# A change to a kernel

A Trainium2 kernel in Tile. Each change is traced through the code before it is run; then its result is given, and at the end why.

## The inputs

From the reference program:

~~~python
D_MODEL = 1024
BATCH = 1
SEQ = 256
DEPTH = 2
GDN_HEADS = D_MODEL // 256
GDN_DK = 128
GDN_DV = 128
GDN_CONV = 4
GDN_CHUNK = 64
MOBA_HEADS = D_MODEL // 128
MOBA_DH = 64
MOBA_BLOCK = 256
MOBA_TOPK = 3
MOBA_QCHUNK = 32
ROPE_DIMS = MOBA_DH // 4
ROPE_THETA = 500000.0
GDN_QK_W = GDN_HEADS * GDN_DK
GDN_V_W = GDN_HEADS * GDN_DV
MOBA_W = MOBA_HEADS * MOBA_DH
D_MIX = GDN_V_W + MOBA_W
IN_SPLITS = (GDN_QK_W, GDN_QK_W, GDN_V_W, GDN_HEADS, GDN_HEADS, GDN_V_W, MOBA_W, MOBA_W, MOBA_W)
N_IN = sum(IN_SPLITS)
D_FF = 256 * ((8 * D_MODEL // 3 + 255) // 256)
FFN_CONV = 3
DEEPNORM_ALPHA = (2 * DEPTH) ** 0.25
DEEPNORM_BETA = (8 * DEPTH) ** -0.25
LN_EPS = 1e-5
NORM_EPS = 1e-6
GRID_W = 64
CTX_LEN = 256
N_MIXERS = 2
RET_HEADS = 4
RET_QK_DIM = D_MODEL // RET_HEADS
RET_V_DIM = 2 * D_MODEL // RET_HEADS
RET_CHUNK = 128
NAT_HEAD_DIM = 32
NAT_HEADS = D_MODEL // NAT_HEAD_DIM
NAT_WIN_ROWS = 8
NAT_WIN_COLS = 16
MLP_HIDDEN = 4 * D_MODEL
ROPE_BASE = 10000.0
def setup_inputs(seed=0):
    out = dict(first_inputs(seed))
    for name, value in second_inputs(seed + 1).items():
        if name != "x":
            out[name + "_2"] = value
    return out
def setup_inputs(seed=0):
    import zlib
    import numpy as np
    out = dict(_drawn_inputs(seed))
    spreads = {}
    factors = {'gdn_norm_g': 8.0, 'ffn_conv_b': 8.0, 'ada_b_2': 3.209, 'nat_rpb_2': 64.0}
    for name, (base, spread) in spreads.items():
        noise = np.random.default_rng([zlib.crc32(name.encode()), seed]).standard_normal(out[name].shape)
        drawn = base * np.exp(spread * noise) if base else spread * noise
        out[name] = jnp.asarray(drawn.astype(out[name].dtype))
    for name, factor in factors.items():
        out[name] = (out[name] * factor).astype(out[name].dtype)
    return out
~~~

## The kernel

This version passes the check below. Parts that the changes do not touch are left out, as marked.

~~~python
from contextlib import ExitStack
import itertools
import numpy as np
import concourse.bass as bass
import concourse.tile as tile
from concourse import mybir
F32 = mybir.dt.float32
F32R = mybir.dt.float32r
AF = mybir.ActivationFunctionType
ALU = mybir.AluOpType
PSUM = bass.MemoryType.PSUM
P = 128
T = 256
D = 1024
KT = 8
FF = 2816
ALPHA = 4.0 ** 0.25
NEG = -1.0e30
ZF = True
ORDER = "0aq1bkfv"
def f32(t):
    return t.bitcast(F32)
class K:
    def __init__(self, ctx, tc, a):
        self.ctx, self.tc, self.nc, self.a = ctx, tc, tc.nc, a
        self.uid = 0
        self.cp = ctx.enter_context(tc.tile_pool(name="cp", bufs=1))
        self.wbufs = 5
        self.wp = ctx.enter_context(tc.tile_pool(name="wp", bufs=self.wbufs))
        self.xp = ctx.enter_context(tc.tile_pool(name="xp", bufs=1))
        self.lp = ctx.enter_context(tc.tile_pool(name="lp", bufs=1))
        self.pp = ctx.enter_context(tc.tile_pool(name="pp", bufs=1, space=PSUM))
        self.route("A")
        self.todo, self.loaded, self.units, self.every, self.ada_pool = [], [], 0, 6, None
        self.rows = []
        self.pre, self.early, self.between = [], [], []
        self.act_set, self.act_load, self.act_group = None, None, []
    def act(self, out, src, func, **kw):
        tc = self.tc
        name = "silu_and_others" if func == AF.Silu else "natural_log_exp_and_others"
        order = mybir.DependencyInfo(mybir.DependencyClass.NoSync, mybir.DependencyReason.DATA)
        if name != self.act_set:
            load = self.nc.scalar.preload_act_table_set(name).ins
            for i in self.act_group:
                tc.add_manual_dep(load, i.name, order, reason="table")
            self.act_set, self.act_load, self.act_group = name, load, []
        i = self.nc.scalar.activation(out, src, func, **kw).ins
        tc.add_manual_dep(i, self.act_load.name, order, reason="table")
        self.act_group.append(i)
    def pace(self):
        self.units += 1
        if self.units > 4 and self.pre:
            self.pre.pop(0)()
        if self.ada_pool and self.units % self.every == 0:
            if len(self.loaded) == 4:
                self.loaded.pop(0)()
            if self.todo:
                self.todo.pop(0)()
        if self.rows:
            self.rows.pop(0)()
    def fill(self):
        while self.loaded:
            self.loaded.pop(0)()
    def nm(self, s):
        self.uid += 1
        return f"{s}_{self.uid}"
    def const(self, name, shape, pool=None):
        t = (pool or self.cp).tile(list(shape), F32, name=self.nm(name), tag=name)
        self.pre.append(lambda: self.nc.sync.dma_start(t, self.a[name]))
        return t
    def bank(self, tag):
        return self.pp.tile([P, 512], F32, name=self.nm("ps" + tag), tag=tag, bufs=dict(A=2, B=3, M=2, D=1)[tag])
    def route(self, tags):
        self.turns = itertools.cycle(tags)
    def psa(self):
        return self.bank(next(self.turns))
    def psb(self):
        return self.bank("B")
    def psm(self):
        return self.bank("M")
    def wunit(self, src, k, c):
        nc, wp = self.nc, self.wp
        n = k * c
        self.pace()
        cut = 2 if self.early else 1
        raw = self.early.pop(0) if self.early else self.load(src, k, n)
        v = lambda t: t[:, :n].rearrange("p (k c) -> p k c", k=k)
        h = wp.tile([P, 1024], F32R, name=self.nm("wh"), tag="wh", bufs=self.wbufs)
        l = wp.tile([P, 1024], F32R, name=self.nm("wl"), tag="wl", bufs=self.wbufs)
        for i in range(cut):
            s = slice(n // cut * i, n // cut * (i + 1))
            self.split(h[:, s], l[:, s], raw[:, s])
        return v(h), v(l)
    def load(self, src, k, n):
        raw = self.wp.tile([P, 1024], F32, name=self.nm("wr"), tag="wr", bufs=4)
        self.nc.sync.dma_start(raw[:, :n].rearrange("p (k c) -> p k c", k=k), src)
        return raw
    def split(self, h, l, src):
        self.nc.scalar.activation(h, src, AF.Copy)
        self.nc.vector.tensor_tensor(l, src, f32(h), op=ALU.subtract)
    def mm_cm(self, tiles, xh, xl, ks, first=True, last=True):
        mm = self.nc.tensor.matmul
        nk = len(ks)
        for i in range(nk + 1):
            if i < nk:
                for wh, wl, ps, s, e in tiles:
                    mm(ps, wh(ks[i][0]), xh(ks[i][1]), start=first and s and i == 0, stop=False)
                    mm(ps, wl(ks[i][0]), xh(ks[i][1]), start=False, stop=False)
            if i > 0:
                for wh, wl, ps, s, e in tiles:
                    mm(ps, wh(ks[i - 1][0]), xl(ks[i - 1][1]), start=False, stop=last and e and i == nk)
    def gemm(self, groups, nk, xh, xl, w0=0, apart=False):
        for k0 in range(0, nk, 4):
            kk = min(4, nk - k0)
            tiles = []
            for w, c0, outs in groups:
                m = len(outs)
                src = w[(w0 + k0) * P:(w0 + k0 + kk) * P, c0:c0 + m * P].rearrange("(k p) c -> p k c", p=P)
                h, l = self.wunit(src, kk, m * P)
                for i, (ps, s, e) in enumerate(outs):
                    tiles.append((lambda k, h=h, i=i: h[:, k, i * P:(i + 1) * P],
                                  lambda k, l=l, i=i: l[:, k, i * P:(i + 1) * P], ps, s, e))
            fl = dict(first=k0 == 0, last=k0 + kk == nk)
            ks = [(k, k0 + k) for k in range(kk)]
            if apart and fl["last"]:
                for t in tiles:
                    self.mm_cm([t], xh, xl, ks, **fl)
            else:
                self.mm_cm(tiles, xh, xl, ks, **fl)
    def banks(self, m, ntok):
        outs = []
        per = 512 // ntok
        for i in range(m):
            if i % per == 0:
                b = self.psa()
            outs.append((b[:, (i % per) * ntok:(i % per + 1) * ntok], i % per == 0, i % per == per - 1 or i == m - 1))
        return outs
    def proj_cm(self, w, col0, ntiles, xh, xl, consume, ntok=T, nk=KT, w0=0):
        for j in range(0, ntiles, 2):
            outs = self.banks(2, ntok)
            self.gemm([(w, col0 + j * P, outs)], nk, xh, xl, w0=w0, apart=j + 2 == ntiles)
            for i in range(2):
                consume(j + i, outs[i][0])
    def proj_parts(self, w, cols, xh, xl, parts, nk=KT, w0=0):
        units = {}
        for c0 in cols:
            for k0 in range(0, nk, 4):
                src = w[(w0 + k0) * P:(w0 + k0 + 4) * P, c0:c0 + 2 * P].rearrange("(k p) c -> p k c", p=P)
                units[c0, k0] = self.wunit(src, 4, 2 * P)
        for sl, consume, after in parts:
            for n, c0 in enumerate(cols):
                if n == 1 and self.between:
                    self.between.pop(0)()
                outs = self.banks(2, T)
                for k0 in range(0, nk, 4):
                    h, l = units[c0, k0]
                    tiles = [(lambda k, i=i: h[:, k, i * P:(i + 1) * P], lambda k, i=i: l[:, k, i * P:(i + 1) * P], *outs[i])
                             for i in range(2)]
                    self.mm_cm(tiles, lambda k: xh(k)[:, sl], lambda k: xl(k)[:, sl], [(k, k0 + k) for k in range(4)],
                               first=k0 == 0, last=k0 + 4 == nk)
                for i in range(2):
                    consume(c0 // P + i, outs[i][0])
            if after:
                after()
    def proj_tm(self, w, col0, xh, xl, consume, tts):
        mm = self.nc.tensor.matmul
        ps = [self.psa() for i in range(len(tts))]
        def part(u, h, l, i0, i1):
            for i in range(i0, i1):
                ts = slice(tts[i] * P, (tts[i] + 1) * P)
                for k in range(2):
                    kk = 2 * u + k
                    mm(ps[i], xh[:, kk, ts], h[:, k], start=kk == 0, stop=False)
                    mm(ps[i], xh[:, kk, ts], l[:, k], start=False, stop=False)
                    mm(ps[i], xl[:, kk, ts], h[:, k], start=False, stop=kk == KT - 1)
        n = len(tts) // 2 if self.between else len(tts)
        units = []
        for u in range(4):
            units.append(self.wunit(w[2 * u * P:(2 * u + 2) * P, col0:col0 + 512].rearrange("(k p) c -> p k c", p=P), 2, 512))
            part(u, *units[u], 0, n)
            if u == 1 and self.between:
                self.between.pop(0)()
        if n < len(tts):
            for u in range(4):
                part(u, *units[u], n, len(tts))
        for i, t in enumerate(tts):
            consume(t, ps[i])
    def proj_tm2(self, w, col0, xh, xl, consume):
        mm = self.nc.tensor.matmul
        units = [self.wunit(w[k0 * P:(k0 + 4) * P, col0:col0 + 256].rearrange("(k p) c -> p k c", p=P), 4, 256) for k0 in (0, 4)]
        def half(i):
            ps = self.psa()
            for k in range(KT):
                h, l = units[k // 4]
                for t in range(2):
                    o = ps[:, T * t:T * t + T]
                    ts = slice((2 * i + t) * P, (2 * i + t + 1) * P)
                    mm(o, xh[:, k, ts], h[:, k % 4], start=k == 0 and t == 0, stop=False)
                    mm(o, xh[:, k, ts], l[:, k % 4], start=False, stop=False)
                    mm(o, xl[:, k, ts], h[:, k % 4], start=False, stop=k == KT - 1 and t == 1)
            for t in range(2):
                consume(2 * i + t, ps[:, T * t:T * t + T])
        return half
    def ln_begin(self, s):
        pool = self.l2 if s else self.lp
        r1 = pool.tile([P, T], F32, name=self.nm("r1"), tag="r1" + s)
        r2 = pool.tile([P, T], F32, name=self.nm("r2"), tag="r2" + s)
        return [r1, r2, None]
    def ln_add(self, st, r, n):
# ... lines 210 to 215 left out
        sq = self.lp.tile([P, T], F32, name=self.nm("sq"), tag="sq", bufs=3)
# ... lines 217 to 222 left out
    def ln_stats(self, st, scale_ones, eps, keep):
        nc = self.nc
        ps = self.psb()
# ... lines 226 to 228 left out
        rstd = self.lp.tile([P, T], F32, name=self.nm("rstd"), tag="rstd")
        m2 = self.lp.tile([P, T], F32, name=self.nm("m2"), tag="sq", bufs=3)
        nc.scalar.activation(m2, mean, AF.Square)
        if keep:
            m = self.lp.tile([P, T], F32, name=self.nm("mean"), tag="sq", bufs=3)
# ... lines 234 to 238 left out
    def rsqrt(self, out, src, eps):
        nc = self.nc
        self.act(out, src, AF.Ln, bias=eps)
        self.act(out, out, AF.Exp, scale=-0.5)
    def consts1(self):
        self.ident = self.const("ident", (P, P))
        self.ut = self.const("ut", (P, P))
        self.ones = self.cp.tile([P, P], F32, name="ones")
        self.nc.vector.memset(self.ones, 1.0)
        self.onesd = self.cp.tile([P, P], F32, name="onesd")
        self.onesv = self.cp.tile([P, P], F32, name="onesv")
        self.nc.vector.memset(self.onesd, 1.0 / D)
        self.nc.vector.memset(self.onesv, 1.0 / P)
        self.eps5 = self.cp.tile([P, 1], F32, name="eps5")
        self.eps6 = self.cp.tile([P, 1], F32, name="eps6")
        self.nc.vector.memset(self.eps5, 1e-5)
        self.nc.vector.memset(self.eps6, 1e-6)
    def ada_begin(self):
        nc, a = self.nc, self.a
        cc = self.const("cc", (P, 2 * KT))
        self.pk2 = self.const("pk2", (P, 72))
        self.adab = self.const("adab", (P, 96))
        self.sc32 = self.cp.tile([P, KT, 32], F32, name="sc32")
        nc.vector.memset(self.sc32, 0.0)
        self.mod = self.cp.tile([P, 2, 2, 48], F32, name="mod")
        def begin():
            self.act(self.sc32[:, :, 0:2], cc.rearrange("p (k m) -> p k m", m=2), AF.Silu)
        self.pre.append(begin)
        self.todo = [lambda g=g, k=k: self.ada_load(0, g, k) for g in range(3) for k in range(KT)]
    def ada_rows(self, pool):
        nc, V = self.nc, self.nc.vector
        sc = pool.tile([P, 2, D], F32, name="scb")
        def begin():
            nc.sync.dma_start(sc, self.a["ccb"])
            self.act(sc, sc, AF.Silu)
        def row(j):
            raw = pool.tile([P, D], F32, name=self.nm("at"), tag="at", bufs=3)
            nc.sync.dma_start(raw, self.a["ada_t1"][j * P:(j + 1) * P])
            for m in range(2):
                pr = pool.tile([P, D], F32, name=self.nm("apr"), tag="apr")
                V.tensor_tensor_reduce(out=pr, in0=raw, in1=sc[:, m], scale=1.0, scalar=0.0,
                                       op0=ALU.mult, op1=ALU.add, accum_out=self.mod[:, 1, m, j:j + 1])
        def end():
            for m in range(2):
                V.tensor_tensor(self.mod[:, 1, m], self.mod[:, 1, m], self.adab[:, 48:96], op=ALU.add)
            for q in (8, 32):
                V.tensor_scalar(self.mod[:, 1, :, q:q + 8], self.mod[:, 1, :, q:q + 8], 1.0, None, op0=ALU.add)
        self.rows = [lambda: None] * 8 + [begin] + [lambda j=j: row(j) for j in range(48)] + [end]
    def ada_load(self, i, g, k):
        raws = []
        for q in range(2):
            raw = self.ada_pool.tile([P, 1024], F32, name=self.nm("ar"), tag="ar", bufs=8)
            c0 = g * 2048 + q * 1024
            self.nc.sync.dma_start(raw, self.a["ada_w"][k * P:(k + 1) * P, c0:c0 + 1024])
            raws.append(raw)
        self.loaded.append(lambda: self.ada_step(i, g, k, raws))
    def ada_step(self, i, g, k, raws):
        nc = self.nc
        if k == 0:
            self.ada_ps = self.bank("D")
        for jj in range(4):
            raw = raws[jj // 2][:, 512 * (jj % 2):512 * (jj % 2) + 512]
            nc.tensor.matmul(self.ada_ps[32 * jj:32 * jj + 32], self.sc32[:, k], raw, start=k == 0, stop=k == KT - 1)
        if k == KT - 1:
            rows = raws[0][:, :512]
            nc.scalar.activation(rows, self.ada_ps, AF.Copy)
            pt = self.bank("D")
            for b in range(4):
                nc.tensor.transpose(pt[:, b * P:(b + 1) * P], rows[:, b * P:(b + 1) * P], self.ident)
            v = pt.rearrange("p (b j m) -> p b j m", b=4, j=4)
            for m in range(2):
                ab = self.adab[:, 48 * i + 16 * g:48 * i + 16 * g + 16].rearrange("p (j b) -> p b j", j=4)
# ... lines 311 to 315 left out
    def mods(self, i, m):
        return [self.mod[:, i, m, 8 * q:8 * q + 8] for q in range(6)]
    def block1(self, stop):
        nc, tc, a = self.nc, self.tc, self.a
        self.x2 = self.xp.tile([P, KT, 2 * T], F32, name="x2")
        self.xh2 = self.xp.tile([P, KT, 2 * T], F32R, name="xh2")
        self.xl2 = self.xp.tile([P, KT, 2 * T], F32R, name="xl2")
        self.x, self.xh, self.xl = (t[:, :, T:] for t in (self.x2, self.xh2, self.xl2))
        def xpart(k):
            nc.sync.dma_start(self.x[:, k:k + 2], a["xT"][k * P:(k + 2) * P].rearrange("(k p) t -> p k t", p=P))
            self.split(self.xh[:, k:k + 2], self.xl[:, k:k + 2], self.x[:, k:k + 2])
        for k in (0, 4):
            xpart(k)
            raw = self.wp.tile([P, 1024], F32, name=self.nm("wr"), tag="wr", bufs=4)
# ... lines 330 to 334 left out
        with ExitStack() as es:
            self.c1 = es.enter_context(tc.tile_pool(name="c1", bufs=1))
# ... lines 337 to 344 left out
    def hybrid(self, L, final):
        nc, tc, a = self.nc, self.tc, self.a
        pk = self.c1.tile([P, 265], F32, name=self.nm("pk"), tag="pk")
# ... lines 348 to 352 left out
        with tc.tile_pool(name=self.nm("mx"), bufs=1) as mp:
            self.mixer(L, mp)
        with tc.tile_pool(name=self.nm("aw"), bufs=1) as self.ada_pool:
            self.out_proj(L)
            with tc.tile_pool(name=self.nm("ff"), bufs=1) as fp:
                self.ffn(L, fp, final)
        self.ada_pool = None
    def mixer(self, L, mp):
# ... lines 361 to 363 left out
        t_ = lambda shape, name, **kw: mp.tile(list(shape), F32, name=self.nm(name), tag=name, **kw)
        t2 = lambda name: mp.tile([P, 4, P], F32, name=self.nm(name), tag="t2", bufs=5)
        t1 = lambda name: mp.tile([P, T], F32, name=self.nm(name), tag="t1", bufs=6)
        V, S, G, PE = nc.vector, nc.scalar, nc.gpsimd, nc.tensor
        self.route("A")
        mixh, mixl = self.xh2[:, :, :T], self.xl2[:, :, :T]
        X = (lambda k: xh[:, k, :], lambda k: xl[:, k, :])
        M = (lambda k: mixh[:, k, :], lambda k: mixl[:, k, :])
        qk = mp.tile([P, 4, 2, T], F32, name=self.nm("qk"), tag="b8")
        vT = mp.tile([P, 4, T], F32, name=self.nm("vT"), tag="a4")
        def conv(n, ps):
            cw = pk["cw"][:, n, :]
            y = t1("cy")
            S.activation(y, ps, AF.Copy, scale=cw[:, 3:4])
            for j in (2, 1, 0):
                s = 3 - j
                V.scalar_tensor_tensor(y[:, s:], ps[:, :T - s], cw[:, j:j + 1], y[:, s:], op0=ALU.mult, op1=ALU.add)
            dst = qk[:, n, 0] if n < 4 else qk[:, n - 4, 1] if n < 8 else vT[:, n - 8]
            self.act(dst, y, AF.Silu)
# ... lines 383 to 386 left out
        def gates():
            self.proj_cm(w, 1544, 4, *X, lambda n, ps: self.act(zT[:, n], ps, AF.Silu))
# ... lines 389 to 391 left out
        wabh = mp.tile([P, KT, 8], F32R, name=self.nm("wabh"), tag="wabh")
        wabl = mp.tile([P, KT, 8], F32R, name=self.nm("wabl"), tag="wabl")
# ... lines 394 to 398 left out
        S.activation(lg, pab[:8, :T], AF.Copy)
        pt = self.psb()
        for c in range(2):
            PE.transpose(pt[:, c * 8:c * 8 + 8], lg[:, c * P:(c + 1) * P], self.ident[:8, :8])
        ptv = pt[:, :16].rearrange("p (c m) -> p c m", m=8)
        sp = t_((P, 2, 4), "sp")
        e1 = t_((P, 2, 4), "e1")
# ... lines 406 to 447 left out
            V.tensor_tensor(qk[:, h, 1], qk[:, h, 1], rn[:, T:], op=ALU.mult)
        DT = [t2("DT") for c in range(2)]
        ATT = [t_((P, 4, P), f"ATT{c}") for c in range(2)]
        INV, ITC, ac = [[t_((P, 4, 32), f"{n}{c}") for c in range(2)] for n in ("INV", "ITC", "ac")]
        LO = [t_((P, 4, 64), f"LO{c}") for c in range(2)]
        blocks = [slice(32 * b, 32 * b + 32) for b in range(4)]
        INT = [t_((P, 4, P), f"INT{c}") for c in range(2)]
        for c in range(2):
            G.memset(LO[c], 0.0)
            G.memset(INT[c], 0.0)
        vb = [t_((P, 4, P), f"vb{c}") for c in range(2)]
        at = [t_((P, 4, P), f"at{c}") for c in range(2)]
        def amask(c, s):
            am = t_((P, 4, 32), "am", bufs=4)
            (V if s < 2 else G).tensor_tensor(am, ac[c], c1["mts"][:, s:s + 1, :].broadcast_to([P, 4, 32]), op=ALU.mult)
            return am
        kbe = t_((P, 4, P), "kbe")
        kde = t_((P, 4, P), "kde")
        qde = t_((P, 4, P), "qde")
        v3 = lambda ps: ps.rearrange("p (h t) -> p h t", h=4)
        v4 = lambda ps: ps[:, :P].rearrange("p (h t) -> p h t", h=4)
        def prepare(c):
            ts = slice(c * P, (c + 1) * P)
            gb, bb = self.psb(), self.psb()
            for h in range(4):
                PE.matmul(gb[:, h * P:(h + 1) * P], gg[:, c, h:h + 1].broadcast_to([P, P]), self.ut, start=True, stop=True)
                PE.matmul(bb[:, h * P:(h + 1) * P], beta[:, c, h:h + 1].broadcast_to([P, P]), self.ident, start=True, stop=True)
            if c == 1:
                self.act(qde, v3(gb), AF.Exp)
                V.tensor_tensor(qde, qde, qk[:, :, 0, ts], op=ALU.mult)
            for h in range(4):
                V.scalar_tensor_tensor(DT[c][:, h], gb[:, h * P:(h + 1) * P], gc[:, c, h:h + 1], c1["dmask"], op0=ALU.subtract, op1=ALU.add)
            self.act(DT[c], DT[c], AF.Exp)
            kb = t2("kb")
            V.tensor_tensor(kb, v3(bb), qk[:, :, 1, ts], op=ALU.mult)
            p1, p2, p3, p4 = self.psb(), self.psb(), self.psb(), self.psb()
            for h in range(4):
                hs = slice(h * P, (h + 1) * P)
                PE.matmul(p1[:, hs], qk[:, h, 1, ts], kb[:, h], start=True, stop=True)
                PE.matmul(p2[:, hs], qk[:, h, 1, ts], qk[:, h, 0, ts], start=True, stop=True)
            V.tensor_tensor(at[c], v3(p1), DT[c], op=ALU.mult)
            V.tensor_tensor(ATT[c], v3(p2), DT[c], op=ALU.mult)
            for h in range(4):
                hs = slice(h * P, (h + 1) * P)
                PE.transpose(p3[:, hs], qk[:, h, 1, ts], self.ident)
                PE.transpose(p4[:, hs], vT[:, h, ts], self.ident)
            for h in range(4):
                hs = slice(h * P, (h + 1) * P)
                if c == 0:
                    V.tensor_scalar(kde[:, h], p3[:, hs], kds[:, h:h + 1], None, op0=ALU.mult)
                else:
                    V.tensor_scalar(kbe[:, h], p3[:, hs], bege[:, h:h + 1], None, op0=ALU.mult)
                V.tensor_scalar(vb[c][:, h], p4[:, hs], beta[:, c, h:h + 1], None, op0=ALU.mult)
            for b in blocks:
                S.activation(ac[c][b], at[c][b, :, b], AF.Copy)
            V.tensor_tensor(ITC[c], c1["mts"][:, 5:6, :].broadcast_to([P, 4, 32]), amask(c, 0), op=ALU.subtract)
            V.transpose(INV[c].rearrange("p h t -> p (h t)"), ITC[c].rearrange("p h t -> p (h t)"))
        def each(ps, lhsT, rhs, pairs=tuple((b, b) for b in blocks)):
            for h in range(4):
                for k, m in pairs:
                    PE.matmul(ps[m, 32 * h:32 * h + 32], lhsT(k, m, h), rhs[k, h], start=True, stop=True)
        b0, b1, b2, b3 = blocks
        lo, up = slice(0, 64), slice(64, P)
        def inverse(c):
            for s in range(1, 5):
                pz, px = self.psb(), self.psb()
                am = amask(c, s)
                each(pz, lambda k, m, h: am[k, h], INV[c])
                zs = t_((P, 4, 32), "zs", bufs=2)
                S.activation(zs, v4(pz), AF.Copy)
                each(px, lambda k, m, h: ITC[c][k, h], zs)
                V.tensor_tensor(INV[c], INV[c], v4(px), op=ALU.subtract)
                V.transpose(ITC[c].rearrange("p h t -> p (h t)"), INV[c].rearrange("p h t -> p (h t)"))
            pz, px, pq = self.psb(), self.psb(), self.psb()
            each(pz, lambda k, m, h: at[c][k, h, m], INV[c], ((b0, b1), (b2, b3)))
            zs = t_((P, 4, 32), "zs", bufs=2)
            for b in (b1, b3):
                S.activation(zs[b], v4(pz)[b], AF.Copy)
            each(px, lambda k, m, h: zs[k, h], ITC[c], ((b1, b0), (b3, b2)))
            each(pq, lambda k, m, h: ITC[c][k, h], zs, ((b1, b1),))
            for i, b in enumerate(blocks):
                V.tensor_copy(INT[c][b, :, b], ITC[c][b])
                if i < 2:
                    V.tensor_copy(LO[c][b, :, b], INV[c][b])
            S.activation(LO[c][b1, :, b0], v4(pq)[b1], AF.Copy, scale=-1.0)
            for k, m in ((b0, b1), (b2, b3)):
                S.activation(INT[c][k, :, m], v4(px)[k], AF.Copy, scale=-1.0)
            pz, px = self.psb(), self.psb()
            zs = t_((P, 4, 64), "zs6", bufs=2)
            for h in range(4):
                PE.matmul(pz[up, 64 * h:64 * h + 64], at[c][lo, h, up], LO[c][lo, h, :], start=True, stop=True)
            S.activation(zs[up], pz[up, :T].rearrange("p (h t) -> p h t", h=4), AF.Copy)
            for h in range(4):
                PE.matmul(px[lo, 64 * h:64 * h + 64], zs[up, h], INT[c][up, h, up], start=True, stop=True)
            S.activation(INT[c][lo, :, up], px[lo, :T].rearrange("p (h t) -> p h t", h=4), AF.Copy, scale=-1.0)
        def finish(c, po):
            ts = slice(c * P, (c + 1) * P)
            o = t_((P, 4, P), f"at{c}")
            S.activation(o, v3(po), AF.Copy)
            sq = t2("sqo")
            S.activation(sq, o, AF.Square)
            pn = self.psb()
            PE.matmul(pn, self.onesv, sq.rearrange("p h t -> p (h t)"), start=True, stop=True)
            rn = t2("rno")
            self.rsqrt(rn, v3(pn), self.eps6)
            V.scalar_tensor_tensor(o, o, pk["ng"], rn, op0=ALU.mult, op1=ALU.mult)
            V.tensor_tensor(o, o, zT[:, :, ts], op=ALU.mult)
            self.split(mixh[:, 0:4, ts], mixl[:, 0:4, ts], o)
        def first():
            inverse(0)
            pu = self.psb()
            for h in range(4):
                PE.matmul(pu[:, h * P:(h + 1) * P], INT[0][:, h], vb[0][:, h], start=True, stop=True)
            u0 = t2("u0")
            V.tensor_copy(u0, v3(pu))
            pS, po0 = self.psb(), self.psb()
            for h in range(4):
                hs = slice(h * P, (h + 1) * P)
                PE.matmul(pS[:, hs], kde[:, h], u0[:, h], start=True, stop=True)
                PE.matmul(po0[:, hs], u0[:, h], ATT[0][:, h], start=True, stop=True)
            st = t2("st")
            V.tensor_copy(st, v3(pS))
            return st, po0
        def second(st):
            inverse(1)
            pw = self.psb()
            for h in range(4):
                PE.matmul(pw[:, h * P:(h + 1) * P], kbe[:, h], INT[1][:, h], start=True, stop=True)
            nw = t2("nw")
            S.activation(nw, v3(pw), AF.Copy, scale=-1.0)
            pv, po1 = self.psb(), self.psb()
            for h in range(4):
                hs = slice(h * P, (h + 1) * P)
                PE.matmul(pv[:, hs], INT[1][:, h], vb[1][:, h], start=True, stop=False)
                PE.matmul(pv[:, hs], nw[:, h], st[:, h], start=False, stop=True)
            vn = t2("vn")
            V.tensor_copy(vn, v3(pv))
            for h in range(4):
                hs = slice(h * P, (h + 1) * P)
                PE.matmul(po1[:, hs], st[:, h], qde[:, h], start=True, stop=False)
                PE.matmul(po1[:, hs], vn[:, h], ATT[1][:, h], start=False, stop=True)
            finish(1, po1)
        qr, kr = self.x2[:, 0:4, :T], self.x2[:, 4:8, :T]
        vm = t_((P, 2, 512), "vm")
        def rope(dst):
            def f(n, ps):
                d = dst[:, n]
                S.activation(d, ps, AF.Copy)
                pr = self.psm()
                PE.matmul(pr[:, :T], c1["roper"], d, start=True, stop=True)
                tm = t1("rt")
                V.tensor_tensor(tm, pr[:, :T], c1["ropes"], op=ALU.mult)
                G.tensor_tensor(d, d, c1["ropec"], op=ALU.mult)
                V.tensor_tensor(d, d, tm, op=ALU.add)
            return f
        for o in ORDER:
            if o == "0": prepare(0)
            elif o == "1": prepare(1)
            elif o == "a": st, po0 = first()
            elif o == "f": finish(0, po0)
            elif o == "b": second(st)
            elif o == "z": gates()
            elif o == "q": self.proj_cm(w, 2056, 4, *X, rope(qr))
            elif o == "k": self.proj_cm(w, 2568, 4, *X, rope(kr))
            elif o == "v": self.proj_tm(w, 3080, xh, xl, lambda t, ps: S.activation(vm[:, t], ps, AF.Copy), (0, 1))
        live = {}
        parts = ((0, P), (P, T))
        def scores(h):
            j, i = divmod(h, 2)
            hp = slice(64 * i, 64 * i + 64)
            ps = self.psm()
            PE.matmul(ps[:, 0:P], qr[hp, j, 0:P], kr[hp, j, 0:P], start=True, stop=True)
            PE.matmul(ps[:, P:P + T], qr[hp, j, P:T], kr[hp, j, :], start=True, stop=True)
            sc = t_((P, 384), "sc", bufs=2)
            mx = t_((P, 2), "mx", bufs=2)
            sm = t_((P, 2), "sm", bufs=2)
            for t, (o, n) in enumerate(parts):
                V.tensor_tensor_reduce(out=sc[:, o:o + n], in0=ps[:, o:o + n], in1=c1["cmask"][:, T - n:],
                                       scale=1.0, scalar=3.0 * NEG, op0=ALU.add, op1=ALU.max, accum_out=mx[:, t:t + 1])
            V.tensor_scalar(mx, mx, -0.125, None, op0=ALU.mult)
            for t, (o, n) in enumerate(parts):
                self.act(sc[:, o:o + n], sc[:, o:o + n], AF.Exp, bias=mx[:, t:t + 1], scale=0.125, accum_out=sm[:, t:t + 1])
            V.reciprocal(sm, sm)
            for t, (o, n) in enumerate(parts):
                V.tensor_scalar(sc[:, o:o + n], sc[:, o:o + n], sm[:, t:t + 1], None, op0=ALU.mult)
            live[h] = sc
        def turn(h):
            j, i = divmod(h, 2)
            sc = live[h]
            pt = self.psm()
            for b in range(3):
                PE.transpose(pt[:, b * P:(b + 1) * P], sc[:, b * P:(b + 1) * P], self.ident)
            pT = t_((P, 384), "pT", bufs=2)
            S.activation(pT, pt[:, :384], AF.Copy)
            live[h] = pT
            if i == 0:
                return
            po = self.psm()
            for i in range(2):
                hp = slice(64 * i, 64 * i + 64)
                vc = slice(j * P + 64 * i, j * P + 64 * i + 64)
                pT = live[2 * j + i]
                PE.matmul(po[hp, 0:P], vm[:, 0, vc], pT[:, 0:P], start=True, stop=True)
                PE.matmul(po[hp, P:T], vm[:, 0, vc], pT[:, P:2 * P], start=True, stop=False)
                PE.matmul(po[hp, P:T], vm[:, 1, vc], pT[:, 2 * P:3 * P], start=False, stop=True)
            self.split(mixh[:, 4 + j], mixl[:, 4 + j], po[:, :T])
        scores(0)
        for h in range(8):
            if h < 7:
                scores(h + 1)
            turn(h)
    def halves(self, w, first, xh, xl, cols, done):
        o = {}
        def half(i, js):
            for j in js:
                if j not in o:
                    o[j] = self.banks(2, T)
                src = w[i * 512:i * 512 + 512, 256 * j:256 * j + 256].rearrange("(k p) c -> p k c", p=P)
                h, l = self.wunit(src, 4, 2 * P)
                tiles = [(lambda k, t=t: h[:, k, t * P:(t + 1) * P], lambda k, t=t: l[:, k, t * P:(t + 1) * P], *o[j][t]) for t in range(2)]
                for ts in (tiles[:1], tiles[1:]) if i != first and j == 3 else (tiles,):
                    self.mm_cm(ts, xh, xl, [(k, 4 * i + k) for k in range(4)], first=i == first, last=i != first)
                if i != first:
                    for t in range(2):
                        done(2 * j + t, o[j][t][0])
        half(first, range(cols))
        def rest():
            half(1 - first, range(cols))
            for j in range(cols, 4):
                half(first, (j,))
                half(1 - first, (j,))
        return rest
    def out_proj(self, L):
        V, pk = self.nc.vector, self.pk
        mixh, mixl = self.xh2[:, :, :T], self.xl2[:, :, :T]
        st_ = self.ln_begin("")
        def done(n, ps):
            V.scalar_tensor_tensor(self.x[:, n], self.x[:, n], ALPHA, ps, op0=ALU.mult, op1=ALU.add)
            self.ln_add(st_, self.x[:, n], n)
        self.route("AM")
        self.halves(self.a["w_out"][L], 1, lambda k: mixh[:, k], lambda k: mixl[:, k], 4, done)()
        self.ln_finish(st_, self.x, self.emit_plain(pk["g1"], pk["b1"]))
    def ln_finish(self, st_, x, emit, last=False):
        nc = self.nc
        mean, rstd = self.ln_stats(st_, self.onesd, self.eps5, last)
        self.fill()
        for n in range(KT):
            (nc.gpsimd if last and n > 4 else nc.vector).tensor_tensor(x[:, n], x[:, n], mean, op=ALU.subtract)
            nc.vector.tensor_tensor(x[:, n], x[:, n], rstd, op=ALU.mult)
            emit(n, x[:, n])
    def emit_plain(self, g, b):
        nc = self.nc
        def f(n, x):
            i = nc.scalar.activation(self.xh[:, n], x, AF.Identity, scale=g[:, n:n + 1], bias=b[:, n:n + 1])
            self.act_group.append(i.ins)
            nc.scalar.activation(x, x, AF.Identity, scale=g[:, n:n + 1], bias=b[:, n:n + 1])
            nc.vector.tensor_tensor(self.xl[:, n], x, f32(self.xh[:, n]), op=ALU.subtract)
        return f
    def emit_mod(self, g, b, sh, sc, xh, xl, keep=True):
        nc = self.nc
        c_ = lambda name: self.lp.tile([P, KT], F32, name=self.nm(name), tag="mc", bufs=12)
        gs, bs, ga, ba = sc, sh, None, None
        if g is not None:
            gs, bs, ga, ba = c_("gs"), c_("bs"), c_("ga"), c_("ba")
            nc.vector.tensor_tensor(gs, g, sc, op=ALU.mult)
            nc.vector.tensor_tensor(bs, b, sc, op=ALU.mult)
            nc.vector.tensor_tensor(bs, bs, sh, op=ALU.add)
            nc.vector.tensor_scalar(ga, g, ALPHA, None, op0=ALU.mult)
            nc.vector.tensor_scalar(ba, b, ALPHA, None, op0=ALU.mult)
        def f(n, x):
            m = self.lp.tile([P, T], F32, name=self.nm("md"), tag="sq", bufs=3)
            i = nc.scalar.activation(xh[:, n], x, AF.Identity, scale=gs[:, n:n + 1], bias=bs[:, n:n + 1])
            self.act_group.append(i.ins)
            nc.scalar.activation(m, x, AF.Identity, scale=gs[:, n:n + 1], bias=bs[:, n:n + 1])
            nc.vector.tensor_tensor(xl[:, n], m, f32(xh[:, n]), op=ALU.subtract)
            if keep:
                if g is not None:
                    nc.gpsimd.tensor_scalar(x, x, ga[:, n:n + 1], ba[:, n:n + 1], op0=ALU.mult, op1=ALU.add)
                else:
                    nc.gpsimd.tensor_scalar(x, x, ALPHA, None, op0=ALU.mult)
        return f
    def emit_last(self, g, b):
        def f(n, x):
            if n in (4, 7):
                (self.nc.gpsimd if n == 4 else self.nc.vector).tensor_scalar(x, x, g[:, n:n + 1], b[:, n:n + 1], op0=ALU.mult, op1=ALU.add)
            else:
                self.nc.scalar.activation(x, x, AF.Identity, scale=g[:, n:n + 1], bias=b[:, n:n + 1])
            if n % 2:
                self.nc.sync.dma_start(self.out[(n - 1) * P:(n + 1) * P].rearrange("(k p) t -> p k t", p=P), self.x[:, n - 1:n + 1])
        return f
    def context(self):
        em = self.emit_mod(None, None, *self.mods(0, 1)[:2], self.xh2[:, :, :T], self.xl2[:, :, :T])
        self.nc.sync.dma_start(self.x2[:, :, :T], self.a["ctxT"].rearrange("(k p) t -> p k t", p=P))
        for n in range(KT):
            em(n, self.x2[:, n, :T])
    def ffn(self, L, fp, final):
        nc, a, pk = self.nc, self.a, self.pk
        V, S = nc.vector, nc.scalar
        w = a["w_up"][L]
        hh = fp.tile([P, 22, T], F32R, name=self.nm("hh"), tag="hh")
        hl = fp.tile([P, 22, T], F32R, name=self.nm("hl"), tag="hl")
        t_ = lambda shape, name, **kw: fp.tile(list(shape), F32, name=self.nm(name), tag=name, **kw)
        X = (lambda k: self.xh[:, k], lambda k: self.xl[:, k])
        self.route("ABMABMB")
        for j in range(0, 22, 2):
            if L == 1 and j == 10 and not final:
                self.context()
            o = [self.banks(2, T) for _ in range(2)]
            self.gemm([(w, half * FF + j * P, o[half]) for half in range(2)], KT, *X)
            for i in range(2):
                y = []
                for half in range(2):
                    n = half * 22 + j + i
                    ps = o[half][i][0]
                    yt = t_((P, T), f"fy{half}", bufs=2)
                    S.activation(yt, ps, AF.Identity, scale=pk["fw"][:, n, 2:3], bias=pk["fb"][:, n:n + 1])
                    for jj in (1, 0):
                        s = 2 - jj
                        V.scalar_tensor_tensor(yt[:, s:], ps[:, :T - s], pk["fw"][:, n, jj:jj + 1], yt[:, s:], op0=ALU.mult, op1=ALU.add)
                    y.append(yt)
                self.act(y[0], y[0], AF.Silu)
                V.tensor_tensor(y[0], y[0], y[1], op=ALU.mult)
                self.split(hh[:, j + i], hl[:, j + i], y[0])
        w = a["w_down"][L]
        st_ = self.ln_begin("")
        def resid(n, ps):
            V.scalar_tensor_tensor(self.x[:, n], self.x[:, n], ALPHA, ps, op0=ALU.mult, op1=ALU.add)
            self.ln_add(st_, self.x[:, n], n)
        self.proj_cm(w, 0, KT, lambda k: hh[:, k], lambda k: hl[:, k], resid, nk=22)
        gb = pk["g2"], pk["b2"]
        self.ln_finish(st_, self.x, self.emit_plain(*gb) if L == 0 else self.emit_last(*gb) if final
                       else self.emit_mod(*gb, *self.mods(0, 0)[:2], self.xh, self.xl))
    def lnp(self, i, j):
        o = 32 * i + 16 * j
        return self.pk2[:, o:o + 8], self.pk2[:, o + 8:o + 16]
    def add_resid(self, streams, n, ps, last):
        for sl, g, st in streams:
            x = self.x2[:, n, sl]
            o = 0 if ps.shape[-1] == T else sl.start
            self.nc.vector.scalar_tensor_tensor(x, ps[:, o:o + T], g[:, n:n + 1], x, op0=ALU.mult, op1=ALU.add)
            if last:
                self.ln_add(st, x, n)
    def block2(self):
        nc, tc, a = self.nc, self.tc, self.a
        C, Lt = slice(0, T), slice(T, 2 * T)
        v2 = lambda sl: (self.xh2[:, :, sl], self.xl2[:, :, sl])
        assert not self.todo and not self.loaded
        self.l2 = self.ctx.enter_context(tc.tile_pool(name="l2", bufs=1))
        st = [(C, self.mods(0, 1)[2], self.ln_begin("c")), (Lt, self.mods(0, 0)[2], self.ln_begin(""))]
        after = [lambda m=m, sl=sl, s=s: self.ln_finish(s, self.x2[:, :, sl], self.emit_mod(*self.lnp(0, 0), *self.mods(0, m)[3:5], *v2(sl)))
                 for m, (sl, _, s) in ((1, st[0]), (0, st[1]))]
        with tc.tile_pool(name="rw", bufs=1) as rw:
            self.retention(rw, st, [after[0], None])
        st = [(C, self.mods(0, 1)[5], self.ln_begin("c")), (Lt, self.mods(0, 0)[5], self.ln_begin(""))]
        with tc.tile_pool(name="m0", bufs=1) as mp:
            self.ada_rows(mp)
            self.between.append(after[1])
            after = [lambda m=m, sl=sl, s=s: self.ln_finish(s, self.x2[:, :, sl], self.emit_mod(
                *self.lnp(0, 1), *self.mods(1, m)[0:2], *v2(sl), keep=m == 0)) for m, (sl, _, s) in ((1, st[0]), (0, st[1]))]
            self.mlp(mp, 0, st, [after[0], None])
            assert not self.rows
        self.between.append(after[1])
        st = [(Lt, self.mods(1, 0)[2], self.ln_begin(""))]
        with tc.tile_pool(name="nt", bufs=1) as np_:
            self.neighbours(np_, st)
        self.ln_finish(st[0][2], self.x2[:, :, Lt], self.emit_mod(*self.lnp(1, 0), *self.mods(1, 0)[3:5], *v2(Lt)))
        st = [(Lt, self.mods(1, 0)[5], self.ln_begin(""))]
        with tc.tile_pool(name="m1", bufs=1) as mp:
            self.mlp(mp, 1, st)
        self.ln_finish(st[0][2], self.x2[:, :, Lt], self.emit_last(*self.lnp(1, 1)), last=True)
    def retention(self, rw, streams, after):
        nc, a = self.nc, self.a
        V, S, G, PE = nc.vector, nc.scalar, nc.gpsimd, nc.tensor
        w_ = lambda shape, name: rw.tile(list(shape), F32, name=self.nm(name), tag=name)
        X = (lambda k: self.xh2[:, k], lambda k: self.xl2[:, k])
# ... lines 823 to 825 left out
        onesv = rw.tile([P, P], F32R, name="ones512")
# ... lines 827 to 831 left out
        with self.tc.tile_pool(name="rt", bufs=1) as rp:
            self.ret_heads(rp, w, X, rope, onesv, wd, lg, streams, after)
    def ret_heads(self, rp, w, X, rope, onesv, wd, lg, streams, after):
        nc, a = self.nc, self.a
        V, S, G, PE = nc.vector, nc.scalar, nc.gpsimd, nc.tensor
        t_ = lambda shape, name, **kw: rp.tile(list(shape), F32, name=self.nm(name), tag=name, **kw)
        r_ = lambda shape, name, **kw: rp.tile(list(shape), F32R, name=self.nm(name), tag=name, **kw)
        def roped(dh, dl):
            def f(n, ps):
                d, tm = t_((P, 512), "rd", bufs=2), t_((P, T), "rtm", bufs=2)
                S.activation(d[:, :T], ps[:, :T], AF.Copy)
                V.tensor_tensor(d[:, T:], ps[:, T:], rope[:, 2 * n], op=ALU.mult)
                V.tensor_tensor(tm[:64], ps[64:, T:], rope[64:, 2 * n + 1], op=ALU.mult)
                V.tensor_tensor(tm[64:], ps[:64, T:], rope[:64, 2 * n + 1], op=ALU.mult)
                V.tensor_tensor(d[:, T:], d[:, T:], tm, op=ALU.add)
                self.split(dh[:, n], dl[:, n], d)
            return f
        dm = t_((P, 4, 512), "o").rearrange("p a b -> p (a b)")[:, 0:5 * 384].rearrange("p (a b) -> p a b", a=5)
        nc.gpsimd.dma_start(dm, a["rdist"])
        def decays(h):
            f, b = lg[:, h:h + 1], lg[:, 4 + h:5 + h]
            e0, e1, e2 = (t_((P, 512), s)[:, :384] for s in ("r1", "r2", "rstd"))
            V.tensor_scalar(e0, dm[:, 0], f, None, op0=ALU.mult)
            V.scalar_tensor_tensor(e0, dm[:, 1], b, e0, op0=ALU.mult, op1=ALU.add)
            self.act(e0, e0, AF.Exp)
            V.tensor_tensor(wd[:, h, 0], e0, dm[:, 2], op=ALU.mult)
            self.act(e1, dm[:, 3], AF.Exp, scale=f)
            self.act(e2, dm[:, 4], AF.Exp, scale=b)
            V.tensor_tensor(wd[:, h, 1], e1, e2, op=ALU.add)
            V.tensor_scalar(wd[:, h, 1], wd[:, h, 1], 1.0 / 16, None, op0=ALU.mult)
        def mm3(ps, pairs, first, last):
            for i, (ah, al, bh, bl) in enumerate(pairs):
                PE.matmul(ps, ah, bh, start=first and i == 0, stop=False)
                PE.matmul(ps, al, bh, start=False, stop=False)
                PE.matmul(ps, ah, bl, start=False, stop=last and i == len(pairs) - 1)
        self.route("AM")
        for h in range(4):
# ... lines 869 to 921 left out
            def gate(n, ps):
                sg = t_((P, 512), "sc", bufs=2)
                self.act(sg, ps, AF.Silu)
                V.tensor_tensor(o[:, n], o[:, n], mean, op=ALU.subtract)
                V.tensor_tensor(o[:, n], o[:, n], rstd, op=ALU.mult)
                V.tensor_tensor(o[:, n], o[:, n], sg, op=ALU.mult)
                self.split(oh[:, n], ol[:, n], o[:, n])
            self.proj_cm(w, 4096 + 512 * h, 4, *X, gate, ntok=512)
            O = (lambda k: oh[:, k], lambda k: ol[:, k])
# ... lines 931 to 936 left out
    def mlp(self, mp, i, streams, after=None):
# ... lines 938 to 941 left out
        X = (lambda k: self.xh2[:, k, off:], lambda k: self.xl2[:, k, off:])
        for c in range(4):
            hh = mp.tile([P, 8, ntok], F32R, name=self.nm("hh"), tag="hh")
            hl = mp.tile([P, 8, ntok], F32R, name=self.nm("hl"), tag="hl")
            def act(n, ps):
                y = mp.tile([P, ntok], F32, name=self.nm("y"), tag="y", bufs=3)
                nc.scalar.activation(y, ps, AF.Relu)
                nc.scalar.activation(hh[:, n], y, AF.Square)
                nc.scalar.activation(y, y, AF.Square)
                nc.vector.tensor_tensor(hl[:, n], y, f32(hh[:, n]), op=ALU.subtract)
            if c == 0 and len(streams) == 2:
                def part(o):
                    def f(n, ps):
                        z = slice(o, o + T)
                        y = mp.tile([P, ntok], F32, name=self.nm("y"), tag="y", bufs=3)[:, :T]
                        nc.scalar.activation(y, ps, AF.Relu)
                        nc.scalar.activation(hh[:, n, z], y, AF.Square)
                        nc.scalar.activation(y, y, AF.Square)
                        nc.vector.tensor_tensor(hl[:, n, z], y, f32(hh[:, n, z]), op=ALU.subtract)
                    return f
# ... lines 962 to 965 left out
            H = (lambda k: hh[:, k], lambda k: hl[:, k])
# ... lines 967 to 973 left out
    def neighbours(self, rp, streams):
        nc, a = self.nc, self.a
        V, S, G, PE = nc.vector, nc.scalar, nc.gpsimd, nc.tensor
        t_ = lambda shape, name, **kw: rp.tile(list(shape), F32, name=self.nm(name), tag=name, **kw)
        r_ = lambda shape, name, **kw: rp.tile(list(shape), F32R, name=self.nm(name), tag=name, **kw)
# ... lines 979 to 988 left out
        def project(j, step):
            if step == 0:
                A, B = stacks[j] = r_((P, 2, 768), "pA"), r_((P, 2, 768), "pB")
                X = (lambda k: self.xh2[:, k], lambda k: self.xl2[:, k])
                if j == 0:
                    def getk(o):
                        return lambda n, ps: self.split(A[:, n - KT, o:o + T], B[:, n - KT, o:o + T], ps)
# ... lines 996 to 998 left out
            elif step == 1:
                A, B = stacks[j]
                def getq(n, ps):
                    S.activation(A[:, n, qs], ps, AF.Copy, scale=scale)
                    V.scalar_tensor_tensor(B[:, n, qs], ps, scale, f32(A[:, n, qs]), op0=ALU.mult, op1=ALU.subtract)
# ... lines 1004 to 1018 left out
        live = {}
        def scores(j, n, i, t):
            h = 4 * (j + n) + i
            b = bias[h % nb]
            if t == 0:
                G.dma_start(b[:, 256:640], a["nbias"][h])
            st = stacks[j][i]
            ps = self.psb()
            PE.matmul(ps, st[0:96, n, t * P:(t + 1) * P], st[0:96, n, ks], start=True, stop=True)
            sc = t_((P, 512), "sc", bufs=4)
            mx = t_((P, 2), "mx", bufs=6)
            v2 = lambda z: z.rearrange("p (a b) -> p a b", a=2)
            bb = v2(b)[:, :, 0:T] if t == 0 else v2(b[:, 0:512])
            V.tensor_tensor_reduce(out=v2(sc), in0=v2(ps), in1=bb, scale=1.0, scalar=3.0 * NEG,
                                   op0=ALU.add, op1=ALU.max, accum_out=mx[:, 0:1])
            V.tensor_scalar(mx[:, 0:1], mx[:, 0:1], -1.0, None, op0=ALU.mult)
            self.act(sc, sc, AF.Exp, bias=mx[:, 0:1], accum_out=mx[:, 1:2])
            V.reciprocal(mx[:, 1:2], mx[:, 1:2])
            V.tensor_scalar(sc, sc, mx[:, 1:2], None, op0=ALU.mult)
            live[j, n, i, t] = sc
        def turn(j, n, i, t):
            sc = live.pop((j, n, i, t))
            if t == 0:
                q = (4 * (j + n) + i) % 5
                live[j, n, i] = self.x2[:, 4 * q - 12:4 * q - 8, :T] if q > 2 else t_((P, 4, T), "pT", bufs=3)
            pT = live[j, n, i]
            pt = self.psm()
            for kt in range(4):
                PE.transpose(pt[:, kt * P:(kt + 1) * P], sc[:, kt * P:(kt + 1) * P], self.ident)
            S.activation(pT[:, :, t * P:(t + 1) * P], pt.rearrange("p (k q) -> p k q", k=4), AF.Copy)
            if i == 3 and t == 1:
                po = self.psb()
                for kt in range(4):
                    for ii in range(4):
                        c = 32 * (4 * n + ii)
                        PE.matmul(po[32 * ii:32 * ii + 32, :T], vs[j][:, kt, c:c + 32], live[j, n, ii][:, kt], start=kt == 0, stop=kt == 3)
                self.split(oh[:, j + n], ol[:, j + n], po[:, :T])
        items = [(j, n, i, t) for j in range(0, KT, 2) for n in range(2) for i in range(4) for t in range(2)]
        ahead, at = 3, (1, 4, 10)
# ... lines 1058 to 1077 left out
def chan(v, n):
    return np.ascontiguousarray(np.asarray(v).reshape(n, P).T)
def constants():
# ... lines 1081 to 1088 left out
    for s in range(5):
        b = 1 << s
        m = (j[:, None] // b == j[None, :] // b + 1) & ((j[:, None] // b) % 2 == 1)
        mts[:, s, :] = np.tile(m.T, (4, 1))
    mts[:, 5] = np.tile(np.eye(32), (4, 1))
# ... lines 1094 to 1113 left out
    for n, pos in enumerate((t // 64, t % 64)):
        ang = (pos.astype(f)[None, :] * inv[:, None]).astype(f).astype(np.float64)
        r2[:, 2 * n] = np.tile(np.cos(ang), (2, 1))
# ... lines 1117 to 1159 left out
def tile_kernel(tc, a, out, stop=None):
    with ExitStack() as ctx:
        k = K(ctx, tc, a)
        k.out = out
        k.consts1()
        k.block1(stop)
        if stop != 1:
            k.block2()
def kernel(**inputs):
    import concourse.bacc as _bacc
    from concourse.bass_utils import run_bass_kernel_spmd as _run
    arrays = {f"in_{n}_dram": v for n, v in layout(inputs).items()}
    nc = _bacc.Bacc("TRN2", target_bir_lowering=False, num_devices=1)
    a = {n[3:-5]: nc.dram_tensor(n, v.shape, mybir.dt.from_np(v.dtype), kind="ExternalInput").ap()
         for n, v in arrays.items()}
    out = nc.dram_tensor("out_0_dram", (D, T), F32, kind="ExternalOutput").ap()
    with tile.TileContext(nc) as tc:
        tile_kernel(tc, a, out)
    r = _run(nc, [arrays], core_ids=[0])
    return np.ascontiguousarray(r.results[0]["out_0_dram"].T)[None]
~~~

## The check

Each version is built for the chip and then run in the instruction-level simulator with its race detector on. The run must end, and the outputs must be finite and agree with the reference within bounds. A version can fail by a data race, a semaphore race, a deadlock, NaN or inf, wrong values, a read of memory that it has not written, or a refusal by the build. The simulator fills memory that was never written with NaN and refuses most reads of bytes that still belong to an earlier tile. Tile gives a tile its slot at its first write; tiles of one tag take their slots in the order in which the code first writes them, while other ready work may be reordered; a deadlock over slots is found when the kernel is built.

## Change 1, to the kernel above

~~~diff
--- before.py
+++ after.py
@@ -17,7 +17,7 @@
 ALPHA = 4.0 ** 0.25
 NEG = -1.0e30
 ZF = True
-ORDER = "0aq1bkfv"
+ORDER = "01afqbkv"
 def f32(t):
     return t.bitcast(F32)
 class K:
@@ -615,7 +615,7 @@
         def scores(h):
             j, i = divmod(h, 2)
             hp = slice(64 * i, 64 * i + 64)
-            ps = self.psm()
+            ps = self.bank("B")
             PE.matmul(ps[:, 0:P], qr[hp, j, 0:P], kr[hp, j, 0:P], start=True, stop=True)
             PE.matmul(ps[:, P:P + T], qr[hp, j, P:T], kr[hp, j, :], start=True, stop=True)
             sc = t_((P, 384), "sc", bufs=2)
@@ -634,7 +634,7 @@
         def turn(h):
             j, i = divmod(h, 2)
             sc = live[h]
-            pt = self.psm()
+            pt = self.bank("M")
             for b in range(3):
                 PE.transpose(pt[:, b * P:(b + 1) * P], sc[:, b * P:(b + 1) * P], self.ident)
             pT = t_((P, 384), "pT", bufs=2)
@@ -642,7 +642,7 @@
             live[h] = pT
             if i == 0:
                 return
-            po = self.psm()
+            po = self.bank("M")
             for i in range(2):
                 hp = slice(64 * i, 64 * i + 64)
                 vc = slice(j * P + 64 * i, j * P + 64 * i + 64)
~~~

### Trace

1. The diff, hunk by hunk.
 - `ORDER` goes from `"0aq1bkfv"` to `"01afqbkv"`. `prepare(1)` moves before `first()`, and `finish(0, po0)` moves directly after it. The q projection moves after both, and `b`, `k`, `v` follow. It touches tag B (3 banks), tags t2 (5), at0, am (4), zs (2), zs6 (2), and mixh/mixl.
 - `scores`: `ps` moves from tag M (2 banks) to tag B (3 banks).
 - `turn`: `pt` is `self.bank("M")`, the body of `psm`.
 - `turn`: `po` likewise.

2. Python names first. `st, po0 = first()` runs at `a`, the third letter. `finish(0, po0)` is fourth and `second(st)` sixth, so both are bound. Each letter occurs once, and `z` is absent both before and after.

3. Bytes `prepare(1)` needs: gg, beta, gc, bege, qk and vT, all made before the loop, since `prepare(0)`/`first()` take the same tensors and nothing in `a` or `q` writes bege or gc. Does running it early overwrite something `first()` reads? It writes DT[1], kb, at[1], ATT[1], qde, kbe, vb[1], ac[1], ITC[1], INV[1] and am. `first()` reads at[0], INV[0], ITC[0], ac[0], INT[0], LO[0], vb[0], kde and ATT[0]. The branch `if c == 0: ... kde[:, h]` / `else: ... kbe[:, h]` separates the only unindexed pair.

4. Bank B. `prepare(0)`: gb and bb fill two slots; gb is freed by the DT subtraction and bb by `V.tensor_tensor(kb, v3(bb), ...)`. p1 takes the third slot, p2 a freed one, and p3/p4 follow after the at and ATT products. `prepare(1)` does the same, with qde as one more reader of gb and no bank held across it.
 - `inverse(0)`: pz, px per trip s=1..4, then pz, px, pq: exactly three. The next pz needs one free slot; the pz, px and pq readers precede it.
 - `first()`: pu is read into u0, then pS and po0. `finish(0)` copies `S.activation(o, v3(po), AF.Copy)` and then takes pn. Peak is three at most. po0 is now released before `inverse(1)` instead of living through it.
 - `second`: pw, pv, po1, then pn: pw is gone after nw, pv after vn. No slot cycle.

5. Tag t2, five slots, in first-write order: DT0, kb, DT1, kb, u0, st, sqo, rno, nw, vn, sqo, rno. DT[c] is last read by the ATT product and kb by the p1 matmuls. From st on, live tiles are st, sqo, rno; in `second` they are st, nw, vn, then sqo, rno. At most five even if none were released early, apart from the first sqo and rno, whose readers all precede nw in code. Fits.

6. Tag at0, one slot: `o = t_((P, 4, P), f"at{c}")` in `finish(0)` needs at[0] released. Are there later readers of at[0]? Its last is `at[c][lo, h, up]` in `inverse(0)`, inside `first()`, ahead of `f`. am, zs and zs6 rotate among tiles read within their own step.

7. Data for the earlier `finish(0)`: onesv and eps6 are memset in `consts1`. zT must be complete before `f`. The passing order reads zT inside `b` after only `q`, which calls `rope(qr)` and never writes zT; neither `0`, `a` nor `1` writes it, so it was produced before the loop. pk's load lies in omitted hybrid lines, but `conv` already reads `pk["cw"]` from that block; the exact load of `ng` is not printed.

8. `pace()` defers constant DMAs by `wunit` count. Could `prepare(1)` now read a constant before its DMA is traced? It uses self.ut, self.ident, dmask and mts, all read already by `prepare(0)` at the first letter. Letters 1, a and f call no `wunit`, so `q` sees the same count before its roper/ropes/ropec reads. k and v keep their counts too, and cmask is read only after the loop.

9. Overlap of outputs: `finish(0)` writes mixh/mixl columns 0..127 of blocks 0..3. The q projection reads `X`, the other token half by `block1`'s views, and writes qr in x2, a different tile. No clobbering.

10. `scores`: B bank, 384 of 512 columns, read by one VectorE reduce whose only PSUM tensor is `ps`. Trip h=0: scores(0), scores(1), turn(0). Trip 6: scores(7), turn(6); trip 7: turn(7). Each ps ends at its reduces. Before h=0 the B holders are po1 and pn, both read inside `finish(1)`. turn(1): pt is copied to pT, then po is used; two M banks suffice. Two start flags in ps clear one bank's bits, per the Trainium skill's PSUM page, yet neither matmul group there accumulates afterwards. po's accumulating pair keeps its order, with no start on that quadrant between its halves.

11. Activation tables: letters in the loop call `act` only with Exp and Ln, one set, so they add no switch between sets; manual edges still run backwards.

12. Weighing: the riskiest change is `finish(0)` reusing at0 early; the placement of `inverse(0)` inside `first()` closes it. PSUM pressure drops. Forecast: the version passes, with the omitted pk load as the small remaining doubt.

Verdict before the run: it passes the check (chance of passing: 94 in 100).

### Result

The version passed the check.

## Why change 1 passed

A near version deadlocked:

~~~text
DeadlockException: Deadlock detected!
Tile psD_947_6524 (needed by I-6525, InstMatmult from kernel.py::619) is waiting for a slot of tag 'D' of pool 'pp' (bufs=1); all of that tag's slots are held by psD_668_4675.
Tile wh_1025_6893 (needed by I-6895, InstActivation from kernel.py::99) is waiting for a slot of tag 'wh' of pool 'wp' (bufs=5); all of that tag's slots are held by wh_1004_6729, wh_1008_6760, wh_1012_6791, wh_1016_6822, wh_1019_6852.
Tile wr_1050_7077 (needed by I-7078, InstDMACopy from kernel.py::96) is waiting for a slot of tag 'wr' of pool 'wp' (bufs=4); all of that tag's slots are held by wr_1024_6891, wr_1029_6931, wr_1034_6971, wr_1047_7071.
[cut]
~~~

From that version to this one:

~~~diff
--- before.py
+++ after.py
@@ -616,5 +616,5 @@
             j, i = divmod(h, 2)
             hp = slice(64 * i, 64 * i + 64)
-            ps = self.bank("D")
+            ps = self.bank("B")
             PE.matmul(ps[:, 0:P], qr[hp, j, 0:P], kr[hp, j, 0:P], start=True, stop=True)
             PE.matmul(ps[:, P:P + T], qr[hp, j, P:T], kr[hp, j, :], start=True, stop=True)
~~~

The easiest place to break is the PSUM tag that `scores` takes, now `ps = self.bank("B")`. A slot serves it if every earlier holder of that slot is released by work traced before it. In B it is: the last holders, po1 and pn of `finish(1, po1)`, are read inside `finish`, and each `ps` ends at its two reduces into sc.

The near version differs only in that line, `ps = self.bank("D")`. Its message says `psD_947_6524`, needed by a matmul of `scores`, waits for the single D slot, held by `psD_668_4675`. The likely holder is `ada_ps`, taken at `if k == 0:` and kept to `k == KT - 1`. By the printed pacing, the first layer's 8 + 44 + 24 = 76 weight units under `ada_pool`, at `every` 6, run 12 or 13 of the 24 steps, so the second group is open when the second mixer starts. Its remaining loads run only under the next `ada_pool`, after that mixer, and the group cannot close. The wh and wr waits are likely the queue behind it.

The rule, from the message and the code: a one-slot tag held across a phase cannot serve a tile inside that phase when the holder's release has to wait for that phase.

On a chip. No chip run of this version is shown, and a pass in the simulator leaves that open.

The trace in hindsight. The forecast was right. Step 10 decided it: "Each ps ends at its reduces", with B's earlier holders read in `finish(1, po1)`. One slip there: "read by one VectorE reduce" is false, since `for t, (o, n) in enumerate(parts)` runs two, over 128 and 256 columns. Step 12 ranked the at0 reuse highest; that access is sound, but the near run puts the sensitive choice at the tag of `scores`. Step 7 on `ng` and where zT is filled, and step 9 on `X`, rested partly on left-out lines; the pass settles those doubts for the simulator.

To carry over. When a change moves a PSUM tile to another tag, list that tag's other holders and check that for at least one slot every earlier holder is released by work traced before the new first write, above all where an accumulator is kept open across paced steps.
